# Hybrid transformer block: three-branch sparse attention, mLSTM branch, gated projections

A Trainium2 kernel in Tile, and a series of changes to it. Each change is traced through the code, then its result is given.

The kernel streams weight tiles from HBM through six `raw` slots, splits most of them into a high and a low `F32R` part on ScalarE and VectorE, and accumulates the products in PSUM. The attention and mLSTM work is written as Python generators such as `t_nq`, kept in the queues `urgent`, `fifo` and `third`, and flags in `done` order their steps in the code. Within `t_nq` a loop of twelve steps pipelines eight (head, token tile) units: scores, bias and maximum, exponential, scaling, transposes, and value products into `o[0]` and `o[1]`, with the compressed branch woven between them. The PSUM tags `sd0` to `sd3` have one buffer each, and SBUF tags such as `tb`, `s`, `pt` and `sq` have four, three, two and one. Tile orders reads and writes by dependencies and passes a slot on only when every access to its tile has finished.

## The inputs

The reference program's inputs, by name, type and shape:

~~~text
x: float32 [1, 256, 4096]
p: float32 [1, 1, 256, 256]
norm_w: float32 [1, 4096]
w_in: float32 [1, 4096, 15424]
ml_conv_w: float32 [1, 4, 2048]
ml_i_bias: float32 [1, 8]
ml_f_bias: float32 [1, 8]
ml_head_norm_w: float32 [1, 8, 256]
nsa_q_norm_w: float32 [1, 128]
nsa_k_norm_w: float32 [1, 3, 128]
cmp_pe_k: float32 [1, 32, 128]
cmp_pe_v: float32 [1, 32, 128]
cmp_k_w1: float32 [1, 4096, 256]
cmp_k_w2: float32 [1, 256, 128]
cmp_v_w1: float32 [1, 4096, 256]
cmp_v_w2: float32 [1, 256, 128]
rel_bias: float32 [32, 16]
w_out: float32 [1, 4096, 4096]
ple_proj: float32 [1, 256, 4096]
ple_gate: float32 [1, 4096, 4096]
~~~

## The kernel

This version passes the check below. Parts that the changes do not touch are left out, as marked.

~~~python
from collections import deque
from contextlib import ExitStack
import numpy as np
import concourse.bass as bass
import concourse.tile as tile
from concourse import mybir
from concourse._compat import with_exitstack
from concourse.masks import make_identity
F32 = mybir.dt.float32
F32R = mybir.dt.float32r
AF = mybir.ActivationFunctionType
OP = mybir.AluOpType
AX = mybir.AxisListType
S = 256
D = 4096
EPS = 1e-6
NEG = -1e30
NCMP = 15
HD = 128
COLS = {"kc": 10256, "vc": 10768, "ks": 11280, "vs": 11792, "kw": 12304, "vw": 12816}
COLS.update({f"nq{i}": 8208 + 512 * i for i in range(4)})
COLS.update({f"mq{i}": 512 * i for i in range(2)})
COLS.update({f"mk{i}": 1024 + 512 * i for i in range(2)})
COLS.update({f"mv{i}": 2048 + 512 * i for i in range(4)})
GATES = [("nz", 0), ("nz", 1), ("mz", 0), ("mo", 0), ("mz", 1), ("mo", 1)]
GATE0 = {"nz": 13376, "mz": 6144, "mo": 4096}
EARLY = {-9: ("vs", "vw"), -8: ("mv0", "mv1"), -7: ("ks", "kw")}
ORDER = ["kc", "vc", "small", -9, -8, -7,
         "nq0", "nq1", "nq2", "nq3", "mq0", "mk0", "mq1", "mk1", "mv2", "mv3"]
WIDE = [n for n in ORDER if n != "small" and n not in EARLY]
LOOK = 3
XN = (16, 19, 22, 25)
RAWB = 6
HALVES = slice(0, 256), slice(256, 512)
def cols(m, j):
    return m[:, :, 256 * j:256 * j + 256]
def stream(m, j, c=slice(0, 512)):
    return m[:, :, 256 * j + c.start // 2:256 * j + c.stop // 2].rearrange("p h b -> p b h")
MIXED = (3, 5, 7, 9, 11, 13)
LATE = (7, 9, 11)
MORE = 1
def _plan(head, mixed, between, tail):
    p = [("C", k) for k in head]
    for m, k in zip(mixed, between):
        ms = m if isinstance(m, tuple) else (m,)
        p += [("a", x) for x in ms] + [("C", k)] + [("c", x) for x in ms]
    return p + [("C", k) for k in tail]
PROJ = [("p", 0), ("p", 1)]
FULL = _plan((0,), (3, 5, 7, (9, 11), 13, 1), (2, 4, 6, 8, 10, 12), (14, 15))
SIX = _plan((0, 1), MIXED, (2, 4, 6, 8, 10, 12), (14, 15))
TWICE = (3, (5, 7), 9, 11, (13, 1))
SHIFT = _plan((0,), TWICE, (2, 4, 6, 8, 10), (12, 14, 15))
PLANS = {g: FULL for g in (-5, -4, -3, -2, 1, 2)}
PLANS[-9] = PLANS[-7] = SIX
PLANS[-8] = _plan((0, 1, 2, 3, 4, 5), (7, 9, 11, 13), (6, 8, 10, 12), (14, 15))
CMP_AT = range(2, 12, 3)
PLANS[-6] = PLANS[-8]
PLANS[-1] = PLANS[3] = SHIFT
PLANS[0] = _plan((0, 1, 2, 3, 4, 5, 6, 7), (9, 11, 13), (8, 10, 12), (14, 15))
PLANS[4] = PLANS[0][:8] + PROJ + PLANS[0][8:]
PLANS.update({g: _plan((0,), (), (), ()) + PROJ + _plan((2,), TWICE, (4, 6, 8, 10, 12), (14, 15)) for g in (5, 6)})
PLANS[7] = _plan((0,), (), (), ()) + PROJ + _plan((1,), MIXED, (2, 4, 6, 8, 10, 12), (14, 15))
class Acc:
    def __init__(self, n):
        self.n, self.i, self.t = n, 0, None
@with_exitstack
def hymba_block(ctx: ExitStack, tc: tile.TileContext, a, out: bass.AP):
    nc = tc.nc
    MM = nc.tensor.matmul
    cp = ctx.enter_context(tc.tile_pool(name="consts", bufs=1))
    sm_ = ctx.enter_context(tc.tile_pool(name="smalls", bufs=1))
    wk = ctx.enter_context(tc.tile_pool(name="work", bufs=1))
    psp = ctx.enter_context(tc.tile_pool(name="psum", bufs=1, space=bass.MemoryType.PSUM))
    drp = ctx.enter_context(tc.tile_pool(name="dram", bufs=1, space=bass.MemoryType.DRAM))
    ctx.enter_context(tc.manual_schedule())
    def bank(bset, i, shape):
        if bset:
            return side(i, shape)
        return psp.tile(shape, F32, tag=f"mm{i // 2}", name=f"mm{i // 2}", bufs=2)
    def side(i, shape):
        return psp.tile(shape, F32, tag=f"sd{i}", name=f"sd{i}")
    def utile(shape):
        return wk.tile(shape, F32, tag="u", name="u", bufs=3)
    def sqtile(shape):
        return wk.tile(shape, F32, tag="sq", name="sq")
    def stile(shape):
        return wk.tile(shape, F32, tag="s", name="s", bufs=3)
    def pttile(shape):
        return wk.tile(shape, F32, tag="pt", name="pt", bufs=2)
    def small(shape, tag, bufs=2):
        return sm_.tile(shape, F32, tag=tag, name=tag, bufs=bufs)
    tables = deque()
    def const(name, shape):
        t = cp.tile(shape, F32, name=name + "_c")
        tables.append(lambda: nc.sync.dma_start(t, a[name]))
        return t
    pad = sm_.tile([128, 16], F32, name="pad")
    nw = cp.tile([128, 32], F32, name="nw")
# ... lines 99 to 102 left out
    oh = wk.tile([33, 912], F32R, tag="sq", name="oh")
    nc.gpsimd.dma_start(oh[:, 0:864], a["onehot"])
    warm = utile([128, 512])
    nc.vector.memset(warm, 0.0)
    nc.scalar.activation(pad[:, 0:1], warm[:, 1:2], AF.Copy)
    wps = side(3, [128, 512])
    for n in (512, 512, 128):
        MM(wps[:, 0:n], warm[:, 128:256], warm[:, 0:n], start=True, stop=True)
    idn = cp.tile([128, 128], F32, name="idn")
    make_identity(nc, idn)
    epst = cp.tile([128, 1], F32, name="epst")
    nc.gpsimd.memset(epst, EPS)
    qnw = const("qnw", [128, 1])
    knw = const("knw", [128, 3])
# ... lines 117 to 123 left out
    w2 = wk.tile([128, 4, 128], F32, tag="w2", name="w2")
    tables.append(lambda: nc.sync.dma_start(w2, a["w2"]))
    rt = cp.tile([128, 2], F32, name="rt")
    cw = cp.tile([128, 3], F32, name="cw")
    biasc = cp.tile([128, 23, 16], F32, name="biasc")
    nc.gpsimd.memset(biasc[:, 15:23], NEG)
    gi = cp.tile([128, 2, 64], F32, name="gi")
    sg = cp.tile([128, 2, 48], F32, name="sg")
    kct = cp.tile([128, 4, 32], F32, name="kct")
    nc.gpsimd.memset(kct, 0.0)
    hmask = cp.tile([128, 4], F32, name="hmask")
    nc.gpsimd.memset(hmask, 0.0)
    for h in range(4):
        nc.gpsimd.memset(hmask[32 * h:32 * h + 32, h:h + 1], 1.0)
    mrow = cp.tile([8, 256], F32, name="mrow")
    gt = cp.tile([128, 3, 8], F32, name="gt")
    em = cp.tile([128, 2, 8], F32, name="em")
    hss = cp.tile([128, 2, 8], F32, name="hss")
    rr = cp.tile([128, 2, 8], F32, name="rr")
    mrow_d = drp.tile([8, 256], F32, name="mrow_d")
    rext_d = drp.tile([16, 384], F32, name="rext_d")
    fifo, urgent, third = deque(), deque(), deque()
    behind = deque()
    done = set()
    def step(queues=None):
        for queue in queues or (urgent, fifo, third):
            if queues is None and queue is fifo and fifo:
                step([third])
            while queue:
                try:
                    next(queue[0])
                    return True
                except StopIteration:
                    queue.popleft()
        return False
    def require(flag):
        n = 0
        while flag not in done:
            n += 1
            assert step() and n < 10000, flag
    def rsqrt(dst, src, n):
        nc.scalar.activation(dst, src, AF.Sqrt, scale=1.0 / n, bias=epst[0:dst.shape[0]])
        nc.vector.reciprocal(dst, dst)
    def scaled(dst, ps, t, eng):
        if eng:
            nc.scalar.activation(dst, ps, AF.Copy, scale=rt[:, t:t + 1])
        else:
            nc.vector.tensor_scalar(dst, ps, rt[:, t:t + 1], None, op0=OP.mult)
    nat = [None] * 4
    def t_rms():
        ssq = small([128, 2, 4], "ssq")
        for j in range(4):
            while f"xn{j}" not in done:
                yield
            for t in range(2):
# ... lines 179 to 181 left out
                yield
        ss = small([128, 2], "ss")
        nc.vector.tensor_reduce(ss, ssq, axis=AX.X, op=OP.add)
        yield
        rsqrt(rt, ss, D)
        nc.vector.tensor_scalar(cw, knw, qnw[:, 0:1], HD ** -0.5, op0=OP.mult, op1=OP.mult)
        yield
    relr = oh[:, 864:896]
    p0 = side(0, [16, 384])
    p1 = side(1, [128, 15, 32])
    def split_rel():
        nc.vector.tensor_copy(relr[:, 0:16], rel33)
        nc.vector.tensor_sub(relr[:, 16:32], rel33, relr[:, 0:16])
    def bias_products():
        for i in range(2):
            MM(p0, relr[:, 16 * i:16 * i + 16], oh[:, 0:384], start=(i == 0), stop=(i == 1))
        for c in range(15):
            i0 = 384 + 128 - 16 * c - 31 + 255
            MM(p1[:, c, :], oh[:, i0:i0 + 128], relr, start=True, stop=True)
    def t_tables():
        rext = stile([16, 384])
        nc.vector.tensor_copy(rext, p0)
        nc.gpsimd.dma_start(rext_d, rext)
        nc.scalar.activation(biasc[:, 0:15], p1[:, :, 0:16], AF.Copy)
        nc.vector.tensor_add(biasc[:, 0:15], p1[:, :, 16:32], biasc[:, 0:15])
        yield
    def evac_u(ps, flag):
        u = utile([128, 2, 512])
        scaled(u[:, 0], ps[0], 0, True)
        scaled(u[:, 1], ps[1], 1, False)
        done.add(flag)
        return u
    def transposed(u, t):
        p = side(t, [128, 4, 128])
        for i in range(4):
            nc.tensor.transpose(p[:, i, :], u[:, t, i * 128:(i + 1) * 128], idn)
        return p
    held = {}
    def t_c(ps, flag, kv):
        u = evac_u(ps, flag)
        yield
        yield
        ct = wk.tile([128, 4, 256], F32, tag="qt", name="ct", bufs=2)
        held[f"c{kv}"] = ct
        pp = [transposed(u, 0), transposed(u, 1)]
        yield
# ... lines 228 to 232 left out
    def t_xp():
        for q in range(4):
            if q % 2 == 0:
                held["xq"] = wk.tile([128, 2, 8, 120], F32, tag=f"nat{q // 2}", name="xq")
# ... lines 237 to 246 left out
    def t_move():
        for kp in (3, 5):
            new = mixed_tiles(kp)
            for to, t in zip(new, cb[kp]):
                nc.scalar.activation(to, t, AF.Copy)
                yield
            cb[kp] = new
        done.add("moved")
    def t_small_evac(ps, flag, st):
        nc.vector.tensor_copy(st, ps[0][:, 0:256])
        done.add(flag)
        yield
    def t_small(st):
# ... lines 260 to 288 left out
        for t in range(2):
            c = slice(t * 128, (t + 1) * 128)
            nc.vector.tensor_tensor_scan(ft[:, c], ones, xf[:, c], 0.0, OP.mult, OP.add)
        yield
        nc.vector.tensor_sub(li, li, ft)
        nc.vector.tensor_tensor_scan(mrow[:, 0:128], li[:, 0:128], li[:, 0:128], 0.0, OP.max, OP.max)
        c0 = small([8, 1], "c0", 1)
        nc.vector.tensor_add(c0, ft[:, 127:128], mrow[:, 127:128])
        nc.vector.tensor_tensor_scan(mrow[:, 128:256], li[:, 128:256], li[:, 128:256], c0, OP.max, OP.max)
# ... lines 298 to 300 left out
        nc.vector.tensor_add(ft, ft, mrow)
        nc.gpsimd.dma_start(mrow_d, mrow)
        yield
        yield
        p = side(1, [128, 5, 8])
        for i, src in enumerate((li[:, 0:128], gx, li[:, 128:256], ft[:, 0:128], ft[:, 128:256])):
            nc.tensor.transpose(p[:, i, :], src, idn[0:8, 0:8])
        yield
        nc.vector.tensor_copy(gt, p[:, 0:3, :])
        nc.scalar.activation(em, p[:, 3:5, :], AF.Exp, scale=-1.0)
        done.add("small")
        yield
    def normed(u):
        sq = sqtile([128, 8, 128])
        v = u.rearrange("p t (h d) -> p (t h) d", d=128)
        nc.scalar.activation(sq, v, AF.Square)
        yield
        ss = small([128, 8], "ss8")
        nc.vector.tensor_reduce(ss, sq, axis=AX.X, op=OP.add)
        yield
        nc.scalar.activation(ss, ss, AF.Sqrt, scale=1.0 / HD, bias=epst)
        yield
        nc.vector.reciprocal(ss, ss)
        nc.vector.tensor_tensor(v, v, ss[:, :, None].to_broadcast([128, 8, 128]), op=OP.mult)
        yield
    def t_k(u, br):
        if br == 0:
            for i, n in enumerate(("kh", "kl")):
                held[n] = wk.tile([128, 4, 2, 256], F32R, tag=f"nat{i}", name=n)
        kh, kl = held["kh"], held["kl"]
        yield from normed(u)
        pp = [transposed(u, 0), transposed(u, 1)]
        yield
        c = cw[:, br + 1:br + 2]
        for t in range(2):
            r = slice(t * 128, (t + 1) * 128)
            nc.scalar.activation(kh[:, :, br, r], pp[t], AF.Copy, scale=c)
            nc.vector.scalar_tensor_tensor(kl[:, :, br, r], pp[t], c, kh[:, :, br, r], op0=OP.mult, op1=OP.subtract)
        yield
    def t_cmp1(ps):
        hs = held["hs"] = pttile([128, 256])
        for kv in range(2):
            r = slice(64 * kv, 64 * kv + 60)
            nc.scalar.activation(hs[r], ps[r], AF.Silu)
        done.add("cmp1")
        yield
    def t_cmp2():
        hs = held["hs"]
        hp = wk.tile([128, 2, 4, 128], F32, tag="qt", name="hp", bufs=2)
        nc.gpsimd.memset(hp, 0.0)
        yield
        pp = [side(2, [128, 2, 60]), side(3, [128, 2, 60])]
        for kv in range(2):
            r = slice(64 * kv, 64 * kv + 60)
            for c in range(2):
                nc.tensor.transpose(pp[kv][:, c, :], hs[r, c * 128:(c + 1) * 128], idn[r, r])
        yield
        hk = stile([128, 2, 60])
        nc.vector.tensor_copy(hk, pp[0])
        for h in range(4):
            for c in range(2):
                nc.vector.tensor_copy(hp[:, c, :, 32 * h:32 * h + NCMP],
                                      pp[1][:, c, :].rearrange("p (g b) -> p g b", b=NCMP))
            if h % 2:
                yield
        pk = side(2, [60, 128])
        pv = side(3, [128, 4, 128])
        for c in range(2):
            MM(pk, hk[:, c, :], w2[:, c, :], start=(c == 0), stop=(c == 1))
        for g in range(4):
            for c in range(2):
                MM(pv[:, g, :], hp[:, c, g, :], w2[:, 2 + c, :], start=(c == 0), stop=(c == 1))
        yield
        ss = small([128, 1], "ss1")
        kn = stile([60, 128])
        nc.scalar.activation(kn, pk, AF.Square, accum_out=ss[0:60])
        vh, vl = held["vcmp"] = [wk.tile([128, 4, 128], F32R, tag=tag, name=n)
                                 for n, tag in (("vh", "vcmp"), ("vl", "w2"))]
        nc.scalar.activation(vh, pv, AF.Copy)
        nc.vector.tensor_sub(vl, pv, vh)
        yield
        rsqrt(ss[0:60], ss[0:60], HD)
        kn = stile([60, 128])
        nc.scalar.activation(kn, pk, AF.Copy, scale=ss[0:60, 0:1])
        yield
        p = side(3, [128, 60])
        nc.tensor.transpose(p, kn, idn[0:60, 0:60])
        yield
        nc.vector.tensor_scalar(kct[:, :, 0:NCMP], p.rearrange("p (g b) -> p g b", b=NCMP), cw[:, 0:1], None, op0=OP.mult)
        done.add("cmp")
        yield
    unread = deque()
    def t_evac(ps, flag):
        held[flag] = evac_u(ps, flag)
        unread.append(flag)
        yield
    def t_norm(flag, g):
        while g and f"bd{g - 1}" not in done:
            yield
        yield from normed(held[flag])
        done.add(f"n{flag}")
    def t_nq(flag, g):
        while f"n{flag}" not in done:
            yield
        u = held.pop(flag)
        pp = [transposed(u, 0), transposed(u, 1)]
        unread.remove(flag)
        yield
        qh, ql = (wk.tile([128, 4, 256], F32R, tag="qt", name=n, bufs=2) for n in ("qh", "ql"))
        qt = sqtile([128, 4, 256])
        for t in range(2):
            r = slice(t * 128, (t + 1) * 128)
            nc.scalar.activation(qh[:, :, r], pp[t], AF.Copy)
            nc.vector.tensor_sub(ql[:, :, r], pp[t], qh[:, :, r])
        yield
        nc.scalar.activation(qt[:, :, 0:128], pp[0], AF.Copy)
        nc.vector.tensor_copy(qt[:, :, 128:256], pp[1])
        tb = {}
        def load_tb(h):
            tb[h] = wk.tile([128, 256], F32, tag="tb", name="tb", bufs=4)
            nc.gpsimd.dma_start(tb[h], bass.AP(tensor=rext_d.tensor,
                                               offset=rext_d.offset + (4 * g + h) * 384 + 1,
                                               ap=[[1, 128], [1, 256]]))
# ... lines 424 to 426 left out
        while "cmp" not in done:
            yield
        pt_ = side(1, [128, 256])
        for h in range(4):
            MM(pt_[32 * h:32 * h + 32], kct[:, g, :], qt[:, h, :], start=True, stop=True)
        yield
        ct = stile([128, 256])
        nc.scalar.activation(ct, pt_, AF.Copy)
        yield
        pc = side(2, [128, 2, 4, 32])
        for t in range(2):
            nc.tensor.transpose(pc[:, t].rearrange("p h c -> p (h c)"), ct[:, t * 128:(t + 1) * 128], idn)
        bd = wk.tile([128, 2, 4, 128], F32R, tag="sq", name="bd")
        sc = small([128, 8, 32], "sc", 1)
        nc.gpsimd.memset(sc, 0.0)
        scv = sc[:, :, 0:NCMP]
        yield
        for t in range(2):
            nc.vector.tensor_tensor(scv[:, 4 * t:4 * t + 4], pc[:, t, :, 0:NCMP],
                                    biasc[:, 8 - 8 * t:23 - 8 * t, 4 * g:4 * g + 4].rearrange("p c h -> p h c"), op=OP.add)
        m8 = small([128, 8], "mx8")
        nc.vector.tensor_reduce(m8, scv, axis=AX.X, op=OP.max)
        nc.vector.tensor_tensor(scv, scv, m8[:, :, None].to_broadcast([128, 8, NCMP]), op=OP.subtract)
        sg4 = sg.rearrange("p t (h b) -> p t h b", b=3)
        def cmp_exp():
            nc.scalar.activation(scv, scv, AF.Exp)
        def cmp_scale():
            sm = small([128, 8], "sm8")
            nc.vector.tensor_reduce(sm, scv, axis=AX.X, op=OP.add)
            nc.vector.reciprocal(sm, sm)
            nc.vector.tensor_tensor(sm.rearrange("p (t h) -> p t h", t=2), sm.rearrange("p (t h) -> p t h", t=2),
                                    sg4[:, :, 4 * g:4 * g + 4, 0], op=OP.mult)
            nc.vector.tensor_tensor(scv, scv, sm[:, :, None].to_broadcast([128, 8, NCMP]), op=OP.mult)
            for t in range(2):
                nc.vector.tensor_tensor(scv[:, 4 * t:4 * t + 4], scv[:, 4 * t:4 * t + 4],
                                        mask01[:, t, None, :].to_broadcast([128, 4, NCMP]), op=OP.mult)
        def cmp_spread():
            vh, vl = held["vcmp"]
            for h in range(4):
                nc.scalar.activation(bd[:, 0, h, :], vh[:, g, :], AF.Copy, scale=hmask[:, h:h + 1])
            nc.vector.tensor_tensor(bd[:, 1], vl[:, g, None, :].to_broadcast([128, 4, 128]),
                                    hmask[:, :, None].to_broadcast([128, 4, 128]), op=OP.mult)
        def cmp_trans():
            pp = psd["c"] = side(1, [128, 2, 128])
            for t in range(2):
                nc.tensor.transpose(pp[:, t, :], sc[:, 4 * t:4 * t + 4, :].rearrange("p h c -> p (h c)"), idn)
        def cmp_values(pct):
            for t in range(2):
                for i, j in ((0, 0), (1, 0), (0, 1)):
                    MM(o[t].rearrange("p h d -> p (h d)"), pct[i][:, t, :], bd[:, j].rearrange("p h d -> p (h d)"),
                       start=(i, j) == (0, 0), stop=False)
        o = [side(2, [128, 4, 128]), side(3, [128, 4, 128])]
        kh, kl, v = held["kh"], held["kl"], held["v"]
        units = [(h, t) for h in range(4) for t in range(2)]
        sb, mx, sums, ptb, psd = {}, {}, {}, {}, {}
        def scores(i):
            h, t = units[i]
            n = 128 * (t + 1)
            psd[i] = side(0, [128, n, 2])
            r = slice(t * 128, (t + 1) * 128)
            k2, kl2 = (m[:, g, :, 0:n].rearrange("p b s -> p s b") for m in (kh, kl))
            MM(psd[i], qh[:, h, r], k2, start=True, stop=False)
            MM(psd[i], ql[:, h, r], k2, start=False, stop=False)
            MM(psd[i], qh[:, h, r], kl2, start=False, stop=True)
            if t == 0 and h + 2 < 4:
                load_tb(h + 2)
        def bias_max(i):
            h, t = units[i]
            n = 128 * (t + 1)
            sb[i] = stile([128, 2, n])
            bias = tb[h][:, n - 1::-1] if n == 256 else tb[h][:, 127::-1]
            nc.vector.tensor_tensor(sb[i], psd[i].rearrange("p s b -> p b s"), bias[:, None, :].to_broadcast([128, 2, n]), op=OP.add)
            mx[i] = small([128, 2], "mx2", 3)
            nc.vector.tensor_reduce(mx[i], sb[i], axis=AX.X, op=OP.max, negate=True)
        def expo(i):
            sums[i] = small([128, 2], "sm2", 3)
            for b in range(2):
                nc.scalar.activation(sb[i][:, b], sb[i][:, b], AF.Exp, bias=mx[i][:, b:b + 1],
                                     accum_out=sums[i][:, b:b + 1])
        def coef(i):
            h, t = units[i]
            nc.vector.reciprocal(sums[i], sums[i])
            nc.vector.tensor_mul(sums[i], sums[i], sg4[:, t, 4 * g + h, 1:3])
        def scale(i):
            for b in range(2):
                nc.scalar.activation(sb[i][:, b], sb[i][:, b], AF.Copy, scale=sums[i][:, b:b + 1])
        def trans(i):
            h, t = units[i]
            psd[i] = side(1, [128, 2, t + 1, 128])
            for b in range(2):
                for s in range(t + 1):
                    nc.tensor.transpose(psd[i][:, b, s, :], sb[i][:, b, s * 128:(s + 1) * 128], idn)
        def copy_pt(i):
            h, t = units[i]
            ptb[i] = pttile([128, 2, t + 1, 128])
            nc.vector.tensor_copy(ptb[i], psd[i])
        def pv(i):
            h, t = units[i]
            for b in range(2):
                for s in range(t + 1):
                    MM(o[t][:, h, :], ptb[i][:, b, s, :], v[:, s, b, g * 128:(g + 1) * 128],
                       start=False, stop=(i == 6 + t and b == 1 and s == t))
        def at(f, i):
            if 0 <= i < 8:
                f(i)
        for i in range(12):
            at(scores, i)
            if i == 2:
                cmp_trans()
            elif i == 4:
                cmp_values(pct)
            at(trans, i - 3)
            at(pv, i - 4)
            at(bias_max, i)
            if i == 0:
                cmp_exp()
            elif i == 1:
                cmp_scale()
            elif i == 2:
                pct = [sm_.tile([128, 2, 128], F32R, tag="pct", name="pct", bufs=1),
                       wk.tile([128, 2, 128], F32R, tag="tb", name="pcl", bufs=4)]
                nc.scalar.activation(pct[0], psd["c"], AF.Copy)
                nc.vector.tensor_sub(pct[1], psd["c"], pct[0])
                cmp_spread()
            elif i == 4:
                done.add(f"bd{g}")
            at(copy_pt, i - 3)
            at(expo, i)
            if i < 8:
                behind.append(lambda i=i: (coef(i), scale(i)))
            yield
        if g % 2 == 0:
            nat[2 + g // 2] = wk.tile([128, 2, 1024], F32, tag=f"nat{2 + g // 2}", name=f"y{2 + g // 2}")
        y = nat[2 + g // 2]
# ... lines 561 to 564 left out
    def t_mqk(flag, k, j):
        u = held.pop(flag)
        pp = [transposed(u, 0), transposed(u, 1)]
        unread.remove(flag)
        c = utile([128, 4, 264])
        nc.gpsimd.memset(c[:, :, 0:3], 0.0)
        yield
        nc.scalar.activation(c[:, :, 3:131], pp[0], AF.Copy)
        nc.vector.tensor_copy(c[:, :, 131:259], pp[1])
        yield
        acc = sqtile([128, 4, 256])
        for h in range(4):
            w = cwt[:, 8 * k + 4 * j + h]
            nc.vector.tensor_scalar(acc[:, h], c[:, h, 0:256], w[:, 0:1], None, op0=OP.mult)
            for i in range(1, 4):
                nc.vector.scalar_tensor_tensor(acc[:, h], c[:, h, i:i + 256], w[:, i:i + 1], acc[:, h],
                                               op0=OP.mult, op1=OP.add)
            yield
        r = wk.tile([128, 4, 256], F32, tag="qt", name="mqk", bufs=2)
        nc.scalar.activation(r, acc, AF.Silu)
        held[f"m{k}"] = r
        yield
    def new_mv(i):
        mv = wk.tile([128, 2080], F32, tag="ab"[i], name="mv")
        held[f"mv{i}"] = mv[:, 0:2056].rearrange("p (t h d) -> p t h d", t=2, h=4)
        nc.gpsimd.memset(held[f"mv{i}"][:, :, :, 256:257], 1.0)
    def t_mv(ps, flag, j):
        if j == 2:
            new_mv(1)
        for t in range(2):
            scaled(held["mv1"][:, t, 2 * (j % 2):2 * (j % 2) + 2, 0:256],
                   ps[t].rearrange("p (h d) -> p h d", d=256), t, t == 0)
        done.add(flag)
        yield
    def t_mlstm(j):
        while j and "ev_mv2" not in done:
            yield
        q, k, v = held["m0"], held["m1"], held[f"mv{j}"]
        mbs = {}
        def load_m(hl):
            mbs[hl] = wk.tile([128, 2, 128], F32, tag="tb", name="mb", bufs=4)
            nc.gpsimd.dma_start(mbs[hl], bass.AP(tensor=mrow_d.tensor, offset=mrow_d.offset + (4 * j + hl) * 256,
                                                 ap=[[0, 128], [1, 256]]))
        for hl in range(2):
            load_m(hl)
        y = nat[j] = wk.tile([128, 2, 1024], F32, tag=f"nat{j}", name=f"y{j}")
        yield
        st = [{} for _ in range(4)]
        def scores(hl):
            ps = st[hl]["ps"] = side(hl % 2, [128, 3, 128])
            MM(ps[:, 0:2, :].rearrange("p a b -> p (a b)"), k[:, hl, 0:128], q[:, hl, :], start=True, stop=True)
            MM(ps[:, 2, :], k[:, hl, 128:256], q[:, hl, 128:256], start=True, stop=True)
        def decay(hl):
            h, mb = 4 * j + hl, mbs.pop(hl)
            if hl + 2 < 4:
                load_m(hl + 2)
            w = st[hl]["w"] = stile([128, 3, 128])
            tm = st[hl]["tm"] = stile([128, 2, 128])
            nc.vector.tensor_tensor(tm, mb, future[:, None, :].to_broadcast([128, 2, 128]), op=OP.add)
            nc.scalar.activation(w[:, 1], mb[:, 1], AF.Exp, bias=gt[:, 1, h:h + 1], scale=-1.0)
        def decay2(hl):
            h, w, tm = 4 * j + hl, st[hl]["w"], st[hl]["tm"]
            nc.scalar.activation(w[:, 0], tm[:, 0], AF.Exp, bias=gt[:, 0, h:h + 1], scale=-1.0)
            nc.scalar.activation(w[:, 2], tm[:, 1], AF.Exp, bias=gt[:, 2, h:h + 1], scale=-1.0)
        def weigh(hl):
            sc = st[hl]["sc"] = pttile([128, 3, 128])
            nc.vector.scalar_tensor_tensor(sc, st[hl]["ps"], 128 ** -0.5, st[hl]["w"], op0=OP.mult, op1=OP.mult)
        def values(hl):
            sc = st[hl]["sc"]
            n = st[hl]["n"] = [side(2, [128, 257]), side(3, [128, 257])]
            MM(n[0], sc[:, 0], v[:, 0, hl, :], start=True, stop=True)
            MM(n[1], sc[:, 1], v[:, 0, hl, :], start=True, stop=False)
            MM(n[1], sc[:, 2], v[:, 1, hl, :], start=False, stop=True)
        def normal(hl):
            h, n = 4 * j + hl, st[hl]["n"]
# ... lines 640 to 664 left out
    def new_stat(c):
        sh[c] = wk.tile([128, 4, 256], F32R, tag=f"sh{c}", name=f"sh{c}")
        sl[c] = wk.tile([128, 4, 256], F32R, tag=f"sl{c}", name=f"sl{c}")
    cb = {}
    def mixed_tiles(kp, tag="b"):
        if tag == "e":
            if kp in (3, 7, 11):
                held["cb"] = wk.tile([128, 2, 2, 4, 128], F32R, tag={3: "a", 7: "nat2", 11: "nat3"}[kp], name="cb")
            t = held["cb"][:, int(kp in (5, 9, 13))]
            return t[:, 0], t[:, 1]
        if tag == "t":
            return [[wk.tile([128, 2, 128], F32R, tag="tb", name="cb", bufs=4) for _ in range(2)] for _ in range(2)]
        if kp == MORE:
            t = wk.tile([128, 2, 4, 128], F32R, tag="a" if tag == "b" else "b", name="cb")
        elif kp in (3, 5):
            t = wk.tile([128, 2, 4, 128], F32R, tag="qt", name="cb", bufs=2)
        elif kp == 7:
            t = wk.tile([128, 2, 4, 128], F32R, tag="sq", name="cb")
        elif kp == 13:
            return [wk.tile([128, 4, 128], F32R, tag="pt", name="cb", bufs=2) for _ in range(2)]
        else:
            if kp == 9:
                held["cb"] = wk.tile([128, 2, 2, 4, 128], F32R, tag=tag, name="cb")
            t = held["cb"][:, int(kp == 11)]
        return t[:, 0], t[:, 1]
    def runs(t, v):
        return [(t[i], v[:, 2 * i:2 * i + 2]) for i in range(2)] if isinstance(t, list) else [(t, v)]
# ... lines 692 to 712 left out
    def t_late():
        while "ml0" not in done:
            yield
        yield from t_mix(LATE[1:], "x", "a")
# ... lines 717 to 794 left out
    def gemm_unit(src, mm, pre=None, post=None, kind="wide"):
        units.append(dict(src=src, mm=mm, pre=pre, post=post, kind=kind))
    ngroup = [0]
    evq = []
    def wide_group(name, w, stat_flag, post, marks=None):
# ... lines 800 to 803 left out
        def start():
            if prev:
                require(prev)
            box["ps"] = [psp.tile([128, 512], F32, tag=f"mm{t}", name=f"mm{t}", bufs=2) for t in range(2)]
# ... lines 808 to 817 left out
            def pre(u=u):
                if u == 0:
                    start()
                if stat_flag and u % 2 == 0:
                    require(f"{stat_flag}{u // 2}")
            def fin(u=u):
                if marks and u % 2:
                    done.add(f"{marks}{u // 2}")
                if u == 15:
                    post(box["ps"], flag)
            gemm_unit(w[u], mm, pre, fin)
    def add(*gens):
        fifo.extend(gens)
    xraw = {}
    def split_x(k):
        c, kk = divmod(k, 4)
        if kk == 0:
            new_stat(c)
        x = xraw[c][:, kk]
        nc.scalar.activation(sh[c][:, kk], x, AF.Copy, scale=nw[:, k:k + 1])
        nc.vector.scalar_tensor_tensor(sl[c][:, kk], x, nw[:, k:k + 1], sh[c][:, kk],
                                       op0=OP.mult, op1=OP.subtract)
    def evac(ps, flag):
        while len(unread) > 1:
            assert step()
        urgent.append(t_evac(ps, flag))
# ... lines 844 to 871 left out
    def small_group():
        flag = "ev_small"
        box = {}
        def post():
            st = pttile([128, 256])
            urgent.append(t_small_evac(box["ps"], flag, st))
            add(t_small(st), t_move())
        prev = evq[-2]
        evq.append(flag)
        def pre():
            require(prev)
            box["ps"] = [psp.tile([128, 512], F32, tag=f"mm{t}", name=f"mm{t}", bufs=2) for t in range(2)]
        for u in range(4):
            def mm(hi, lo, u=u):
                for j in range(8):
                    c, k = divmod(8 * u + j, 4)
                    MM(box["ps"][0][:, 0:256], hi[:, j], sh[c][:, k], start=(u == 0 and j == 0), stop=False)
                    MM(box["ps"][0][:, 0:256], hi[:, j], sl[c][:, k], start=False, stop=(u == 3 and j == 7))
# ... lines 890 to 893 left out
        def pre():
            if u == 0:
                require("own-9")
                cbox["ps"] = side(3, [128, 256])
            if u % 4 == 0:
                require(f"xq{u // 4}")
        def mm(raw, _):
            o = cbox["ps"]
            for j in range(2):
                l = 2 * u + j
                for kv in range(2):
                    MM(o[64 * kv:64 * kv + 60], xq[l // 8][:, l % 8, 60 * kv:60 * kv + 60],
                       raw[:, j, 256 * kv:256 * kv + 256], start=(l == 0), stop=(l == 31))
        gemm_unit(a["w1"][u], mm, pre, (lambda: urgent.append(t_cmp1(cbox["ps"]))) if u == 15 else None, kind="raw")
    def t_p():
# ... lines 909 to 911 left out
        ph, pl = (wk.tile([128, 2, 256], F32R, tag=tag, name=n) for n, tag in (("ph", "w2"), ("pl", "vcmp")))
# ... lines 913 to 917 left out
    def load_x(g, t):
        if t == 0:
            nat[g] = wk.tile([128, 2, 1024], F32, tag=f"nat{g}", name=f"x1_{g}")
        nc.sync.dma_start(nat[g][:, t], a["x"][t * 128:(t + 1) * 128, g * 1024:(g + 1) * 1024])
# ... lines 922 to 1021 left out
    def t_early_own(g, own, us):
# ... lines 1023 to 1029 left out
        if g == -9:
            held["v"] = wk.tile([128, 2, 2, 512], F32, tag="b", name="vsw")
# ... lines 1032 to 1046 left out
    def emit(seq):
        for acc, s, m in seq:
            MM(acc.t, s, m, start=acc.i == 0, stop=acc.i == acc.n - 1)
            acc.i += 1
    def pair_group(g, w, stat):
# ... lines 1052 to 1078 left out
        def blocks(kp):
            c, b = kp // 2, 2 * (kp % 2)
            return lambda k, t: (sh[c][:, b + k, t * 128:(t + 1) * 128], sl[c][:, b + k, t * 128:(t + 1) * 128])
        def product(acc, st, hi, lo):
            return [(acc, st[0], hi), (acc, st[1], hi), (acc, st[0], lo)]
        def both(*products):
            emit([p for ps in zip(*products) for p in ps])
        def mixed(kp, i):
            return [t[i // 2][:, i % 2] if isinstance(t, list) else t[:, i] for t in cb[kp]]
        def new_activations(g, chunks, b):
            if g < 0:
                add(t_stat([(c, (c * 512 + 2048) % 4096, f"p1_{c}", f"y{c}") for c in chunks], range(16), b, 1 + b, 2 - 2 * b))
            else:
                add(t_stat([(c, c * 512, f"p2_{c}", f"r{c}") for c in chunks], (), b, 1 + b, 2 - 2 * b))
        def finish(kp):
            if g in (-1, 3):
                left[kp // 2] -= 1
                if not left[kp // 2]:
                    done.add(f"p{1 + (g == 3)}_{kp // 2}")
        first, first_a = [True], [True]
        def unit(src, split, mm, kp=None, opens=False, post=None):
            def pre():
                if first[0]:
# ... lines 1102 to 1119 left out
        def split_and_sum(r, kp=None):
            low = split_all(r)
            def rest():
                hl = low()
                if opened and opened[0][0] != kp:
                    sums(*opened.popleft())
                return hl
            return rest
# ... lines 1128 to 1149 left out
            def post():
                if k:
                    finish(kp)
            unit(w[kp, k], split, mm, kp, post=post)
        def a_units(kp):
            def split1(r):
                raw[kp] = [r]
                return split_one(r)
            def split2(r):
                raw[kp].append(r)
                low = split_all(r, keep=True)
                def rest():
                    hl = low()
                    sums(kp, 0)
                    opened.extend(((kp, 1), (kp, 2)))
                    return hl
                return rest
            def mm1(hi, lo):
                emit(product(oth[0], blocks(kp)(0, 0), stream(hi, 0), stream(lo, 0)))
            def mm2(hi, lo):
                both(product(own[0][0], mixed(kp, 2), stream(hi, 0), stream(lo, 0)),
                     product(own[0][1], blocks(kp)(1, 0), stream(hi, 1), stream(lo, 1)))
# ... lines 1172 to 1174 left out
            def mm1(hi, lo):
                both(product(oth[3], mixed(kp, 1), stream(hi, 0), stream(lo, 0)),
                     product(oth[1], mixed(kp, 3), stream(hi, 1), stream(lo, 1)))
            def mm2(hi, lo):
                both(product(oth[2], mixed(kp, 0), stream(hi, 0), stream(lo, 0)),
                     product(own[1][1], blocks(kp)(1, 1), stream(hi, 1), stream(lo, 1)))
            def post():
                finish(kp)
                if last:
                    urgent.append(t_x1_oth(g, oth) if 0 <= g < 4 else t_out_oth(g, oth, us))
                    if g in (-1, 3):
                        new_activations(g, range(2), 0)
            unit(None, lambda _: split_and_sum(raw[kp][0], kp), mm1)
            unit(None, lambda _: split_and_sum(raw[kp][1], kp), mm2, post=post)
        def p_unit(j):
            box = {}
            def pre():
                require("p")
                require(f"own{g - 1}")
                if g == 4:
                    require("r7")
                box["ps"] = [bank(1 - bset, 2 * j + t, [128, 512]) for t in range(2)]
            def mm(hi, lo):
                ps, ph, pl = box["ps"], held["ph"], held["pl"]
                for t in range(2):
                    tk = slice(t * 128, (t + 1) * 128)
                    for k in range(2):
                        MM(ps[t], ph[:, k, tk], stream(hi, k), start=(k == 0), stop=False)
                        MM(ps[t], pl[:, k, tk], stream(hi, k), start=False, stop=False)
                        MM(ps[t], ph[:, k, tk], stream(lo, k), start=False, stop=(k == 1))
            def t_pj():
                if j == 0:
                    pj[0] = wk.tile([128, 2, 2, 512], F32, tag="a", name="pj")
                for t in range(2):
                    nc.scalar.activation(pj[0][:, j, t], box["ps"][t], AF.Copy)
                if j == 1:
                    done.add(f"pj{g}")
                yield
# ... lines 1213 to 1231 left out
                def late(t=t, after=after):
                    if after:
                        after()
                    require("y5" if g == 0 else "y7")
                    load_x(g, t)
# ... lines 1237 to 1273 left out
    def load(n):
# ... lines 1275 to 1279 left out
        raws[n] = wk.tile([128, 8, 64] if units[n]["kind"] == "narrow" else [128, 2, 512], F32, tag="raw", name="raw", bufs=RAWB)
# ... lines 1281 to 1285 left out
        if n in XN:
            j = XN.index(n)
            nat[j] = wk.tile([128, 2, 1024], F32, tag=f"nat{j}", name=f"xn{j}")
# ... lines 1289 to 1292 left out
    def split_tiles():
        return (wk.tile([128, 2, 512], F32R, tag="whi", name="whi", bufs=LOOK + 1),
                wk.tile([128, 2, 512], F32R, tag="wlo", name="wlo", bufs=LOOK + 1))
    def split_all(r, keep=False):
        hi, lo = split_tiles()
        nc.scalar.activation(hi, r, AF.Copy)
        def low():
            nc.vector.tensor_sub(lo, r, hi)
            held_raw[0] -= not keep
            return hi, lo
        return low
    def split_one(r):
        hi, lo = split_tiles()
        nc.scalar.activation(cols(hi, 0), cols(r, 1), AF.Copy)
        def low():
            nc.vector.tensor_sub(cols(lo, 0), cols(r, 1), cols(hi, 0))
            return hi, lo
        return low
    lows = {}
    def split_high(n):
# ... lines 1313 to 1318 left out
        elif kind == "narrow":
            hl = wk.tile([128, 8, 128], F32R, tag="whi", name="whl", bufs=LOOK + 1)
            nc.scalar.activation(hl[:, :, 0:64], r, AF.Copy)
            def low():
                nc.vector.tensor_sub(hl[:, :, 64:128], r, hl[:, :, 0:64])
                held_raw[0] -= 1
                return hl, None
# ... lines 1326 to 1349 left out
    N = len(units)
    loads = deque(n for n in range(N) if units[n]["src"] is not None)
    def load_some():
        while loads and held_raw[0] < RAWB:
            held_raw[0] += 1
            load(loads.popleft())
# ... lines 1356 to 1387 left out
def _bucket(dist):
    n = np.maximum(dist, 0)
    nf = np.maximum(n, 1).astype(np.float32)
    large = 16 + (np.log(nf / np.float32(16)) / np.float32(np.log(8.0)) * np.float32(16)).astype(np.int32)
    return np.where(n < 16, n, np.minimum(large, 31))
def _onehot():
    d = np.concatenate([np.arange(384) - 128, np.arange(480) - 255])
    o = np.zeros((33, d.size), np.float32)
    o[np.where(d < 0, 32, _bucket(d)), np.arange(d.size)] = 1.0
    return o
def _blocks(w, cols):
    k = w.shape[0]
    o = np.empty((len(cols), k // 256, 128, 2, 512), w.dtype)
    for g, c in enumerate(cols):
        b = w[:, c:c + 512]
        o[g] = b.reshape(k // 256, 2, 128, 256, 2).transpose(0, 2, 4, 1, 3).reshape(k // 256, 128, 2, 512)
    return o
def _pairs(w):
    v = w.reshape(16, 2, 128, -1, 2, 256, 2)[:, :, :, :, ::-1].transpose(3, 0, 1, 2, 6, 4, 5)
    return np.ascontiguousarray(v).reshape(-1, 16, 2, 128, 2, 512)
# ... lines 1408 to 1445 left out
def kernel(**inputs):
# ... lines 1447 to 1450 left out
    args = {n: nc.dram_tensor(f"in_{n}", v.shape, mybir.dt.from_np(v.dtype), kind="ExternalInput").ap()
            for n, v in arrays.items()}
    out = nc.dram_tensor("out_x", (S, D), F32, kind="ExternalOutput").ap()
# ... lines 1454 to 1458 left out
~~~

## The check

Each version is built for the chip and then run in the instruction-level simulator with its race detector on. The run must end, and the outputs must be finite and agree with the reference within bounds. A version can fail by a data race (a PSUM bank conflict among them), a semaphore race, a deadlock, NaN or inf, wrong values, a read of memory that it has not written, or a refusal by the build. The simulator fills memory that was never written with NaN and refuses most reads of bytes that still belong to an earlier tile. Tile gives a tile its slot at its first write; tiles of one tag take their slots in the order in which the code first writes them, while other ready work may be reordered; a deadlock over slots is found when the kernel is built.

## Change 1, to the kernel above

~~~diff
--- before.py
+++ after.py
@@ -474,7 +474,7 @@
             for t in range(2):
                 for i, j in ((0, 0), (1, 0), (0, 1)):
                     MM(o[t].rearrange("p h d -> p (h d)"), pct[i][:, t, :], bd[:, j].rearrange("p h d -> p (h d)"),
-                       start=(i, j) == (0, 0), stop=False)
+                       start=False, stop=False)
         o = [side(2, [128, 4, 128]), side(3, [128, 4, 128])]
         kh, kl, v = held["kh"], held["kl"], held["v"]
         units = [(h, t) for h in range(4) for t in range(2)]
~~~

The change gives the first product that `cmp_values` writes into each of `o[0]` and `o[1]` `start=False` instead of `start=True`. Two things are to be checked: whether that product overwrites what earlier tiles left in the `sd2` and `sd3` banks, and whether the `pv` products, all `start=False`, add onto a sum that holds only this group's compressed branch.

`pc = side(2, [128, 2, 4, 32])` is the tile that `t_nq` puts into `sd2` ahead of `o[0]`. Its two fp32 transposes fill columns 0 to 255 of the bank's 512, and VectorE reads 15 of every 32 for `scv`. The PSUM page of the Trainium skill states that an fp32 transpose sets the written-bits, that only TensorE changes them, and that a matmul without the first flag adds wherever a bit is set. The second transpose leaves at least columns 128 to 255 marked, which are head 1 of `o[0]`.

At `i == 4` `cmp_values` takes `t` = 0 first. Its 512-column product now adds in the marked columns, so it reads bytes that still belong to `pc`, and the simulator refuses the read. `o[1]` in `sd3` loses its start likewise, but comes second.

The `pv` products, 8 into `o[0]` and 16 into `o[1]`, are all `start=False`, so no product into `o` clears the bits. On a chip head 1 would carry the compressed scores in its sum.

Verdict: it reads memory that it has not written, or goes out of bounds.

Result: the version read memory that it had not written, or went out of bounds.

~~~text
RuntimeError: Attempt to read data for psum tensor sd2_3801 (id: 58) accessed memory that's potentially conflicting with
  - sd2_3772 (line 81, id: 57)
~~~

## Change 2, to the kernel above

~~~diff
--- before.py
+++ after.py
@@ -131,10 +131,7 @@
     sg = cp.tile([128, 2, 48], F32, name="sg")
     kct = cp.tile([128, 4, 32], F32, name="kct")
     nc.gpsimd.memset(kct, 0.0)
-    hmask = cp.tile([128, 4], F32, name="hmask")
-    nc.gpsimd.memset(hmask, 0.0)
-    for h in range(4):
-        nc.gpsimd.memset(hmask[32 * h:32 * h + 32, h:h + 1], 1.0)
+    vcmp = wk.tile([128, 4, 128], F32, tag="vcmp", name="vcmp")
     mrow = cp.tile([8, 256], F32, name="mrow")
     gt = cp.tile([128, 3, 8], F32, name="gt")
     em = cp.tile([128, 2, 8], F32, name="em")
@@ -374,10 +371,7 @@
         ss = small([128, 1], "ss1")
         kn = stile([60, 128])
         nc.scalar.activation(kn, pk, AF.Square, accum_out=ss[0:60])
-        vh, vl = held["vcmp"] = [wk.tile([128, 4, 128], F32R, tag=tag, name=n)
-                                 for n, tag in (("vh", "vcmp"), ("vl", "w2"))]
-        nc.scalar.activation(vh, pv, AF.Copy)
-        nc.vector.tensor_sub(vl, pv, vh)
+        nc.scalar.activation(vcmp, pv, AF.Copy)
         yield
         rsqrt(ss[0:60], ss[0:60], HD)
         kn = stile([60, 128])
@@ -433,10 +427,11 @@
         ct = stile([128, 256])
         nc.scalar.activation(ct, pt_, AF.Copy)
         yield
-        pc = side(2, [128, 2, 4, 32])
+        pc = side(0, [128, 2, 4, 32])
         for t in range(2):
             nc.tensor.transpose(pc[:, t].rearrange("p h c -> p (h c)"), ct[:, t * 128:(t + 1) * 128], idn)
-        bd = wk.tile([128, 2, 4, 128], F32R, tag="sq", name="bd")
+        bd = sqtile([128, 4, 128])
+        nc.gpsimd.memset(bd, 0.0)
         sc = small([128, 8, 32], "sc", 1)
         nc.gpsimd.memset(sc, 0.0)
         scv = sc[:, :, 0:NCMP]
@@ -448,6 +443,7 @@
         nc.vector.tensor_reduce(m8, scv, axis=AX.X, op=OP.max)
         nc.vector.tensor_tensor(scv, scv, m8[:, :, None].to_broadcast([128, 8, NCMP]), op=OP.subtract)
         sg4 = sg.rearrange("p t (h b) -> p t h b", b=3)
+        pct = small([128, 2, 128], "pct", 1)
         def cmp_exp():
             nc.scalar.activation(scv, scv, AF.Exp)
         def cmp_scale():
@@ -460,21 +456,14 @@
             for t in range(2):
                 nc.vector.tensor_tensor(scv[:, 4 * t:4 * t + 4], scv[:, 4 * t:4 * t + 4],
                                         mask01[:, t, None, :].to_broadcast([128, 4, NCMP]), op=OP.mult)
-        def cmp_spread():
-            vh, vl = held["vcmp"]
             for h in range(4):
-                nc.scalar.activation(bd[:, 0, h, :], vh[:, g, :], AF.Copy, scale=hmask[:, h:h + 1])
-            nc.vector.tensor_tensor(bd[:, 1], vl[:, g, None, :].to_broadcast([128, 4, 128]),
-                                    hmask[:, :, None].to_broadcast([128, 4, 128]), op=OP.mult)
+                r = slice(32 * h, 32 * h + 32)
+                nc.scalar.activation(bd[r, h, :], vcmp[r, g, :], AF.Copy)
         def cmp_trans():
-            pp = psd["c"] = side(1, [128, 2, 128])
+            pp = side(1, [128, 2, 128])
             for t in range(2):
                 nc.tensor.transpose(pp[:, t, :], sc[:, 4 * t:4 * t + 4, :].rearrange("p h c -> p (h c)"), idn)
-        def cmp_values(pct):
-            for t in range(2):
-                for i, j in ((0, 0), (1, 0), (0, 1)):
-                    MM(o[t].rearrange("p h d -> p (h d)"), pct[i][:, t, :], bd[:, j].rearrange("p h d -> p (h d)"),
-                       start=(i, j) == (0, 0), stop=False)
+            return pp
         o = [side(2, [128, 4, 128]), side(3, [128, 4, 128])]
         kh, kl, v = held["kh"], held["kl"], held["v"]
         units = [(h, t) for h in range(4) for t in range(2)]
@@ -532,10 +521,12 @@
         for i in range(12):
             at(scores, i)
             if i == 2:
-                cmp_trans()
-            elif i == 4:
-                cmp_values(pct)
+                pp = cmp_trans()
             at(trans, i - 3)
+            if i == 3:
+                for t in range(2):
+                    MM(o[t].rearrange("p h d -> p (h d)"), pct[:, t, :], bd.rearrange("p h d -> p (h d)"),
+                       start=True, stop=False)
             at(pv, i - 4)
             at(bias_max, i)
             if i == 0:
@@ -543,12 +534,7 @@
             elif i == 1:
                 cmp_scale()
             elif i == 2:
-                pct = [sm_.tile([128, 2, 128], F32R, tag="pct", name="pct", bufs=1),
-                       wk.tile([128, 2, 128], F32R, tag="tb", name="pcl", bufs=4)]
-                nc.scalar.activation(pct[0], psd["c"], AF.Copy)
-                nc.vector.tensor_sub(pct[1], psd["c"], pct[0])
-                cmp_spread()
-            elif i == 4:
+                nc.vector.tensor_copy(pct, pp)
                 done.add(f"bd{g}")
             at(copy_pt, i - 3)
             at(expo, i)
~~~

The change replaces the high/low split of the compressed branch by single `F32` tiles `vcmp`, `bd` and `pct`, with one product per `t`. Two things are to be checked: whether the `sq` slot can pass on when `bd{g}` is set at `i == 2` and `bd` is read at `i == 3`, and whether `vcmp` keeps its values until the last group's read, before `pl` takes its tag.

`bd` is zeroed by a memset and filled by four copies inside `cmp_scale` at `i == 1`; `pct` is copied at `i == 2`. Two products read both at `i == 3`, ahead of `pv(0)` at `i == 4`. `pc` moves to `sd0`, and VectorE's reads of it stand in the code before `scores(0)` takes that buffer. The flag lets the next group's `t_norm` write a new `sq` tile earlier in the code than those products. That tag has one slot, and Tile returns it only after every reader of `bd`, so the new Square waits. The products need `bd`, `pct`, `sd2` and `sd3`; `scale(0)`, queued at `i == 0`, reads only `sb[0]` and `sums[0]`. None of these reads the new `sq` tile, and what they need from ScalarE, the copies into `bd` and `scale(0)` included, stands ahead of that Square in the code, so the wait ends.

`vcmp` is written once, all 512 columns, from `pv` in `t_cmp2` before `done.add("cmp")`, and `t_nq` waits for that flag. Four groups with four copies each make 16 reads, the last at `i == 1` of group 3. `pl` shares the single `vcmp` slot, so its first write waits for all 16 and cannot overwrite a value still needed.

Verdict: it passes the check.

Result: the version passed the check.

## Change 3, to the kernel above

~~~diff
--- before.py
+++ after.py
@@ -542,13 +542,13 @@
                 cmp_exp()
             elif i == 1:
                 cmp_scale()
-            elif i == 2:
-                pct = [sm_.tile([128, 2, 128], F32R, tag="pct", name="pct", bufs=1),
-                       wk.tile([128, 2, 128], F32R, tag="tb", name="pcl", bufs=4)]
+            elif i == 3:
+                pct = [wk.tile([128, 2, 128], F32R, tag="tb", name="pct", bufs=4) for _ in range(2)]
                 nc.scalar.activation(pct[0], psd["c"], AF.Copy)
                 nc.vector.tensor_sub(pct[1], psd["c"], pct[0])
+            elif i == 2:
                 cmp_spread()
-            elif i == 4:
+            elif i == 5:
                 done.add(f"bd{g}")
             at(copy_pt, i - 3)
             at(expo, i)
~~~

The change writes both halves of `pct` at `i == 3`, into two tiles of tag `tb`, and sets `bd{g}` at `i == 5`. Two things are to be checked: whether `tb[0]` and `tb[1]` have had their last read when `pct` needs their slots, and whether `trans(0)` can take `sd1` when the copies out of `psd["c"]` come after it in the code.

`bias_max(i)` reads `tb[h]` for units 2h and 2h+1, so `tb[0]` is last read by `bias_max(1)` and `tb[1]` by `bias_max(3)`. `scores(2)` loads `tb[3]`, so four bias tiles precede both `pct` tiles in the four slots. `pct[0]` can take the slot of `tb[0]`. `pct[1]` needs another, and the first to come free is that of `tb[1]`, after `bias_max(3)`.

`bias_max(3)` writes `sb[3]`, a tile of tag `s` with `bufs=3`. `sb[0]`, `sb[1]` and `sb[2]` hold all three, and the first release is that of `sb[0]`, whose last reader is `trans(0)`.

`trans(0)` needs the single `sd1` buffer, still held by `psd["c"]`. Its last readers are the two copies into `pct`, and `nc.vector.tensor_sub(pct[1], psd["c"], pct[0])` cannot start without a slot for `pct[1]`. It also stands after `bias_max(3)` in the code, on the same engine. So `pct[1]` waits for `bias_max(3)`, that for `sb[0]`, that for `trans(0)`, that for `sd1`, and `sd1` for `pct[1]`. The circle is closed, and reordering opens none of its links.

Verdict: it deadlocks.

Result: the version deadlocked.

~~~text
DeadlockException: Deadlock detected!
Tile sd1_3926 (needed by I-3927, InstMatmult from kernel.py::518) is waiting for a slot of tag 'sd1' (without tag= or offset=, a tile's tag is its name) of pool 'psum' (bufs=1); all of that tag's slots are held by sd1_3885.
Tile s_3929 (needed by I-3930, InstTensorTensor from kernel.py::498) is waiting for a slot of tag 's' (without tag= or offset=, a tile's tag is its name) of pool 'work' (bufs=3); all of that tag's slots are held by s_3809, s_3843, s_3888.
Tile raw_3947 (needed by I-3948, InstDMACopy from kernel.py::1285) is waiting for a slot of tag 'raw' (without tag= or offset=, a tile's tag is its name) of pool 'work' (bufs=6); all of that tag's slots are held by raw_3735, raw_3755, raw_3779, raw_3822, raw_3862, raw_3905.
[cut]
~~~

## Change 4, to the kernel above

~~~diff
--- before.py
+++ after.py
@@ -460,20 +460,18 @@
             for t in range(2):
                 nc.vector.tensor_tensor(scv[:, 4 * t:4 * t + 4], scv[:, 4 * t:4 * t + 4],
                                         mask01[:, t, None, :].to_broadcast([128, 4, NCMP]), op=OP.mult)
-        def cmp_spread():
             vh, vl = held["vcmp"]
             for h in range(4):
                 nc.scalar.activation(bd[:, 0, h, :], vh[:, g, :], AF.Copy, scale=hmask[:, h:h + 1])
             nc.vector.tensor_tensor(bd[:, 1], vl[:, g, None, :].to_broadcast([128, 4, 128]),
                                     hmask[:, :, None].to_broadcast([128, 4, 128]), op=OP.mult)
-        def cmp_trans():
-            pp = psd["c"] = side(1, [128, 2, 128])
+        def cmp_trans(pp):
             for t in range(2):
                 nc.tensor.transpose(pp[:, t, :], sc[:, 4 * t:4 * t + 4, :].rearrange("p h c -> p (h c)"), idn)
         def cmp_values(pct):
             for t in range(2):
                 for i, j in ((0, 0), (1, 0), (0, 1)):
-                    MM(o[t].rearrange("p h d -> p (h d)"), pct[i][:, t, :], bd[:, j].rearrange("p h d -> p (h d)"),
+                    MM(o[t].rearrange("p h d -> p (h d)"), pct[:, i, t, :], bd[:, j].rearrange("p h d -> p (h d)"),
                        start=(i, j) == (0, 0), stop=False)
         o = [side(2, [128, 4, 128]), side(3, [128, 4, 128])]
         kh, kl, v = held["kh"], held["kl"], held["v"]
@@ -512,7 +510,14 @@
                 nc.scalar.activation(sb[i][:, b], sb[i][:, b], AF.Copy, scale=sums[i][:, b:b + 1])
         def trans(i):
             h, t = units[i]
-            psd[i] = side(1, [128, 2, t + 1, 128])
+            if i:
+                psd[i] = side(1, [128, 2, t + 1, 128])
+            else:
+                tp = side(1, [128, 4, 128])
+                psd[0] = tp[:, 0:2].rearrange("p b (s q) -> p b s q", s=1)
+                tp = tp[:, 2:4]
+                cmp_trans(tp)
+                psd["c"] = tp
             for b in range(2):
                 for s in range(t + 1):
                     nc.tensor.transpose(psd[i][:, b, s, :], sb[i][:, b, s * 128:(s + 1) * 128], idn)
@@ -531,9 +536,7 @@
                 f(i)
         for i in range(12):
             at(scores, i)
-            if i == 2:
-                cmp_trans()
-            elif i == 4:
+            if i == 4:
                 cmp_values(pct)
             at(trans, i - 3)
             at(pv, i - 4)
@@ -542,12 +545,10 @@
                 cmp_exp()
             elif i == 1:
                 cmp_scale()
-            elif i == 2:
-                pct = [sm_.tile([128, 2, 128], F32R, tag="pct", name="pct", bufs=1),
-                       wk.tile([128, 2, 128], F32R, tag="tb", name="pcl", bufs=4)]
-                nc.scalar.activation(pct[0], psd["c"], AF.Copy)
-                nc.vector.tensor_sub(pct[1], psd["c"], pct[0])
-                cmp_spread()
+            elif i == 3:
+                pct = wk.tile([128, 2, 2, 128], F32R, tag="pt", name="pct", bufs=2)
+                nc.scalar.activation(pct[:, 0], psd["c"], AF.Copy)
+                nc.vector.tensor_sub(pct[:, 1], psd["c"], pct[:, 0])
             elif i == 4:
                 done.add(f"bd{g}")
             at(copy_pt, i - 3)
~~~

The change moves the compressed branch's transposes into `trans(0)`, sharing one `sd1` tile, puts `pct` under tag `pt`, and spreads `bd` inside `cmp_scale`. Two things are to be checked: whether the two `pt` slots can serve `pct` and each `ptb` tile in the order of their first writes, and whether both halves of the shared `sd1` tile stay intact until they are copied out.

At `i == 3` the code writes `pct` and then, in `copy_pt(0)`, `ptb[0]`: two tiles in two `pt` slots. At `i == 4` `cmp_values` issues six products, the last reads of `pct`, and `pv(0)` issues the last two reads of `ptb[0]`. `copy_pt(1)` follows both in the code and takes the first slot that they free; `copy_pt(2)` at `i == 5` takes the next. The six products also need `bd`, filled in `cmp_scale` at `i == 1`, and no further `pt` slot. Their first product per `t` keeps `start=True`, ahead of `pv(0)`.

`tp` is 512 fp32 columns, one whole bank: `psd[0]` has columns 0 to 255 and `psd["c"]` has 256 to 511. Four transposes fill disjoint columns, and the PSUM page of the Trainium skill says that the first flag clears bits, not data. The copies into `pct` and `ptb[0]` all stand at `i == 3`, before `trans(1)` asks for `sd1`. Within `t_nq`, the tile that `trans(0)` waits for in `sd1` is `pt_`, which the `ct` copy has read, so `sb[0]` is released without any wait on `pct`.

Verdict: it passes the check.

Result: the version passed the check.

## Change 5, to the kernel above

~~~diff
--- before.py
+++ after.py
@@ -543,8 +543,7 @@
             elif i == 1:
                 cmp_scale()
             elif i == 2:
-                pct = [sm_.tile([128, 2, 128], F32R, tag="pct", name="pct", bufs=1),
-                       wk.tile([128, 2, 128], F32R, tag="tb", name="pcl", bufs=4)]
+                pct = [wk.tile([128, 2, 128], F32R, tag="tb", name="pct", bufs=4) for _ in range(2)]
                 nc.scalar.activation(pct[0], psd["c"], AF.Copy)
                 nc.vector.tensor_sub(pct[1], psd["c"], pct[0])
                 cmp_spread()
~~~

The change allocates both halves of `pct` at `i == 2` from tag `tb`, where one half came from its own `pct` tag before. Two things are to be checked: whether two of the four `tb` slots can be released when both halves are first written, given the bias tiles still to be read, and whether `psd["c"]` is fully read before `trans(0)` takes `sd1`.

Tag `tb` has four slots. `bias_max(2)` at `i == 2` reads `tb[1]`, and `scores(0)` and `scores(2)` load `tb[2]` and `tb[3]`, so all four bias tiles are first written before either half of `pct`. `tb[0]` is last read by `bias_max(1)` at `i == 1`, and `pct[0]` takes its slot. The other three still have reads to come; the first to finish is `tb[1]`, with `bias_max(3)` at `i == 3`. `pct[1]` must wait for that read.

Both reads of `psd["c"]` stand before `trans(0)` in the code. The second is the `tensor_sub` that writes `pct[1]`, so without a `tb` slot `psd["c"]` keeps the only `sd1` buffer and `trans(0)` waits.

`trans(0)` is the last reader of `sb[0]`. With `sb[0]`, `sb[1]` and `sb[2]` in the three `s` slots, `bias_max(3)` has none for `sb[3]`. It cannot read `tb[1]`, `tb[1]` keeps its slot, and `pct[1]` never gets one. The wait runs in a circle.

Verdict: it deadlocks.

Result: the version deadlocked.

~~~text
DeadlockException: Deadlock detected!
Tile raw_3909 (needed by I-3910, InstDMACopy from kernel.py::1284) is waiting for a slot of tag 'raw' (without tag= or offset=, a tile's tag is its name) of pool 'work' (bufs=6); all of that tag's slots are held by raw_3712, raw_3735, raw_3755, raw_3779, raw_3822, raw_3862.
Tile pct_3893 (needed by I-3895, InstTensorTensor from kernel.py::548) is waiting for a slot of tag 'tb' of pool 'work' (bufs=4); all of that tag's slots are held by pct_3892, tb_3709, tb_3807, tb_3883.
Tile sd1_3930 (needed by I-3931, InstMatmult from kernel.py::518) is waiting for a slot of tag 'sd1' (without tag= or offset=, a tile's tag is its name) of pool 'psum' (bufs=1); all of that tag's slots are held by sd1_3885.
[cut]
~~~
